# A change to a kernel

A Trainium2 kernel in raw Bass for eight cores. Each change is traced through the code before it is run; then its result is given, and at the end why.

## The inputs

From the reference program:

~~~python
D_MODEL = 1024
BATCH = 32
SEQ = 256
DEPTH = 1
DEC_BATCH = 8
DEC_SEQ = 4096
PAST_LEN = 512
GRID_W = 64
D_RNN = 1024
RNN_HEADS = 16
RNN_HEAD_DIM = D_RNN // RNN_HEADS
CONV_W = 4
CONV_LEFT = 2
LRU_C = 8.0
D_GMLP = 1024
GMLP_GROUPS = 8
GMLP_GROUP_DIM = D_GMLP // GMLP_GROUPS
CHUNK = 128
D_FF = 2816
N_MOD = 9
EPS = 1e-6
IN_COLS = 2 * D_RNN + 2 * D_GMLP + 2 * D_MODEL
IN_SPLITS = (D_RNN, 2 * D_RNN, 2 * D_RNN + D_GMLP, 2 * D_RNN + 2 * D_GMLP,
             2 * D_RNN + 2 * D_GMLP + D_MODEL)
kernel_name = "hybrid_rglru_gmlp_diffusion_step"
def setup_inputs(seed: int = 0) -> dict:
    key = jax.random.key(seed)
    ks = jax.random.split(key, 40)
    nrm = lambda k, shape, s: jax.random.normal(k, shape, jnp.float32) * s
    gain = lambda k, shape: 1.0 + 0.02 * jax.random.normal(k, shape, jnp.float32)
    L = DEPTH
    a0 = jax.random.uniform(ks[18], (L, 2, D_RNN), jnp.float32, 0.9, 0.999)
    return {
        "x_prompt": nrm(ks[0], (BATCH, SEQ, D_MODEL), 1.0),
        "x_sample": nrm(ks[1], (DEC_BATCH, DEC_SEQ, D_MODEL), 1.0),
        "state_rnn_fwd": nrm(ks[2], (DEC_BATCH, DEPTH, D_RNN), 1.0),
        "state_rnn_bwd": nrm(ks[3], (DEC_BATCH, DEPTH, D_RNN), 1.0),
        "c": nrm(ks[4], (DEC_BATCH, D_MODEL), 1.0),
        "c_ctx": nrm(ks[5], (D_MODEL,), 1.0),
        "w_mod": nrm(ks[6], (L, D_MODEL, N_MOD * D_MODEL), D_MODEL ** -0.5),
        "b_mod": nrm(ks[7], (L, N_MOD * D_MODEL), 0.02),
        "norm1": gain(ks[8], (L, D_MODEL)),
        "norm2": gain(ks[9], (L, D_MODEL)),
        "norm3": gain(ks[10], (L, D_MODEL)),
        "ff1_gate": nrm(ks[11], (L, D_MODEL, D_FF), D_MODEL ** -0.5),
        "ff1_up": nrm(ks[12], (L, D_MODEL, D_FF), D_MODEL ** -0.5),
        "ff1_down": nrm(ks[13], (L, D_FF, D_MODEL), D_FF ** -0.5),
        "w_in": nrm(ks[14], (L, D_MODEL, IN_COLS), D_MODEL ** -0.5),
        "conv_w": nrm(ks[15], (L, CONV_W, D_RNN), CONV_W ** -0.5),
        "conv_b": nrm(ks[16], (L, D_RNN), 0.02),
        "w_r": nrm(ks[17], (L, 2, RNN_HEADS, RNN_HEAD_DIM, RNN_HEAD_DIM), RNN_HEAD_DIM ** -0.5),
        "b_r": nrm(ks[19], (L, 2, D_RNN), 0.02),
        "w_i": nrm(ks[20], (L, 2, RNN_HEADS, RNN_HEAD_DIM, RNN_HEAD_DIM), RNN_HEAD_DIM ** -0.5),
        "b_i": nrm(ks[21], (L, 2, D_RNN), 0.02),
        "lam": jnp.log(a0 / (1.0 - a0)),
        "gmlp_norm": gain(ks[22], (L, D_GMLP)),
        "w_s": nrm(ks[23], (L, GMLP_GROUPS, CHUNK, CHUNK), CHUNK ** -0.5),
        "b_s": gain(ks[24], (L, GMLP_GROUPS, CHUNK)),
        "w_br": nrm(ks[25], (L, D_RNN, D_MODEL), D_RNN ** -0.5),
        "w_bg": nrm(ks[26], (L, D_GMLP, D_MODEL), D_GMLP ** -0.5),
        "w_out": nrm(ks[27], (L, D_MODEL, D_MODEL), D_MODEL ** -0.5),
        "ff2_gate": nrm(ks[28], (L, D_MODEL, D_FF), D_MODEL ** -0.5),
        "ff2_up": nrm(ks[29], (L, D_MODEL, D_FF), D_MODEL ** -0.5),
        "ff2_down": nrm(ks[30], (L, D_FF, D_MODEL), D_FF ** -0.5),
        "norm_f": gain(ks[31], (D_MODEL,)),
    }
~~~

## The kernel

This version passes the check below. Parts that the changes do not touch are left out, as marked.

~~~python
import contextlib
import math
import numpy as np
import concourse.bass as bass
import concourse.mybir as mybir
from concourse.bass_utils import run_bass_kernel_spmd
F32 = mybir.dt.float32
BF16 = mybir.dt.bfloat16
I32 = mybir.dt.int32
AF = mybir.ActivationFunctionType
ALU = mybir.AluOpType
D = 1024
DFF = 2816
NJ = DFF // 128
NT = 10
EPS = 1e-6
GR = 32
DMABW = 270000.0
SWITCH_BIAS = 6.0
PE_LAT = 0.15
R_C0, R_C1, R_BMOD, R_N1, R_N2, R_N3, R_NF = 0, 8, 16, 88, 96, 104, 112
R_CW, R_CB, R_BR, R_BI, R_LAM, R_SF, R_SB = 128, 160, 168, 184, 200, 216, 224
class Lazy:
    def __init__(self, vb, f):
        self.vb = vb
        self.f = f
    def get(self):
        return self.f(self.vb.b)
class VB:
    def __init__(self, i):
        self.i = i
        self.b = None
        self.left = 0
        self.users = []
def res(x):
    return x.get() if isinstance(x, Lazy) else x
class Prog:
    ENG = ("pe", "act", "dve", "pool", "sp")
    def __init__(self):
        self.ops = []
        self.last_w = {}
        self.readers = {}
        self.now = 0.0
        self.grp = None
        self.first = False
        self.groups = {}
    def add(self, eng, emit, reads=(), writes=(), dma=False, dur=0.1, tbl=None, cost=0.0, vbs=()):
        i = len(self.ops)
        deps = set()
        lw = self.last_w
        rd = self.readers
        for k in reads:
            j = lw.get(k)
            if j is not None:
                deps.add(j)
            if type(k) is tuple and k[0] == "vb":
                for j in rd.get(k, ()):
                    if self.ops[j]["eng"] != eng:
                        deps.add(j)
        for k in writes:
            j = lw.get(k)
            if j is not None:
                deps.add(j)
            r = rd.get(k)
            if r:
                deps.update(r)
        deps.discard(i)
        for k in reads:
            r = rd.get(k)
            if r is None:
                r = rd[k] = []
            r.append(i)
        for k in writes:
            lw[k] = i
            rd[k] = []
        for v in vbs:
            v.left += 1
        g = self.grp if eng == "act" and tbl is not None else None
        if g is not None:
            n = self.groups.setdefault(g, [0, 0])
            n[1] += 1
            if self.first:
                n[0] += 1
        self.ops.append(dict(eng=eng, emit=emit, dma=dma, deps=deps, dur=dur, tbl=tbl, cost=cost, vbs=vbs, t=self.now, i=i,
                             grp=g, first=g is not None and self.first))
    def schedule(self, nbanks, lat, pe_lat, dma_lat, switch, bias):
# ... lines 87 to 102 left out
        def unlock(i):
            g = ops[i]["grp"]
            if g is not None and ops[i]["first"]:
                groups[g][0] -= 1
                grt[g] = max(grt[g], rt[i])
            ready[ops[i]["eng"]].append(i)
        def at(e, i):
            g = ops[i]["grp"]
            if g is not None:
                if groups[g][0]:
                    return None
                if lock is not None and g != lock:
                    return None
                return max(free[e], rt[i], grt[g])
            if lock is not None and e == "act" and ops[i]["tbl"] is not None and not (ops[i]["tbl"] & 4):
                return None
            return max(free[e], rt[i])
# ... lines 120 to 125 left out
        def opens(op):
            return [v for v in op["vbs"] if v.b is None]
# ... lines 128 to 210 left out
    def build(self, nc, stack, dma_ring):
# ... lines 212 to 214 left out
        for i, op in enumerate(ops):
            if op["dma"]:
                e = op["eng"]
                n = n_dma[e]
                K = dma_ring[e]
# ... lines 220 to 255 left out
        esem = {e: stack.enter_context(nc.semaphore("s_" + e)) for e in self.ENG}
        dsem = {e: [stack.enter_context(nc.semaphore("d_%s%d" % (e, j))) for j in range(dma_ring[e])]
                for e in self.ENG if n_dma[e] > 0}
        cnt = {e: 0 for e in self.ENG}
        for i, op in enumerate(ops):
            if op["dma"]:
                e = op["eng"]
                n = op["dma_n"]
                K = dma_ring[e]
# ... lines 265 to 272 left out
        def run(engname, eng):
# ... lines 274 to 283 left out
            if engname in dsem:
                n = n_dma[engname]
                K = dma_ring[engname]
# ... lines 287 to 290 left out
        def _(e):
            run("pe", e)
        @block.scalar
        def _(e):
            run("act", e)
        @block.vector
        def _(e):
            run("dve", e)
        @block.gpsimd
        def _(e):
            run("pool", e)
        @block.sync
        def _(e):
            run("sp", e)
def build_nc():
    nc = bass.Bass("TRN2", target_bir_lowering=False)
    P = Prog()
    def din(name, shape):
        return nc.dram_tensor(name, list(shape), F32, kind="ExternalInput").ap()
    def dout(name, shape):
        return nc.dram_tensor(name, list(shape), F32, kind="ExternalOutput").ap()
    def dscr(name, shape, dt):
        return nc.dram_tensor(name, list(shape), dt, kind="Internal").ap()
# ... lines 314 to 322 left out
    PIECES = {"mod": (18, 4096), "gu1": (11, 4096), "wd1": (8, 2816), "wx": (2, 4096), "wg": (2, 4096),
              "wv": (2, 4096), "wu": (2, 4096), "f1": (4, 4096), "f2": (4, 4096), "wo": (2, 4096),
              "gu2": (11, 4096), "wd2": (8, 2816)}
    WSRC = {k: din("w_" + k, [n, 128, m]) for k, (n, m) in PIECES.items()}
    WSCR = {k: dscr("s_" + k, [n, 128, m], BF16) for k, (n, m) in PIECES.items() if k != "mod"}
    XA = dscr("XA", [NT, 128, 4096], F32)
    HMS = dscr("HMS", [NT, 128, 4096], BF16)
    XCS = dscr("XCS", [8, 128, 5120], F32)
    HFS = dscr("HFS", [8, 128, 5120], F32)
    XB = dscr("XB", [2, 128, 4096], F32)
    XM3 = dscr("XM3", [3, 128, 4096], BF16)
    BSHS = dscr("BSHS", [2, D], BF16)
    with contextlib.ExitStack() as top:
        INFO = {}
        cur = [16640]
        def al(name, shape, dt, at=None):
            n = int(np.prod(shape[1:])) * (2 if dt == BF16 else 4)
            off = cur[0] if at is None else at
            if at is None:
                cur[0] += (n + GR - 1) // GR * GR
            h = nc.alloc_sbuf_tensor_at(name, list(shape), dt, offset=off)
            INFO[h[:].name] = (off, 2 if dt == BF16 else 4)
            return h
        PS = top.enter_context(nc.psum_tensor("PS", [128, 8, 512], F32))
# ... lines 347 to 361 left out
        def ks(*aps):
            out = []
            for a in aps:
                if a is not None and not isinstance(a, (int, float)):
                    out.extend(keys(a))
            return out
        def vbs(*aps):
            return tuple({a.vb.i: a.vb for a in aps if isinstance(a, Lazy)}.values())
        def cols(ap):
            ap = ap.f(0) if isinstance(ap, Lazy) else ap
            n = 1
            for _, m in ap.ap[1:]:
                n *= m
            return n
        bcnt = [0]
        def nb():
            bcnt[0] += 1
            return VB(bcnt[0])
        def bank(v):
            return Lazy(v, lambda b: PS[:, b, :])
        def bankc(v, lo, hi):
            return Lazy(v, lambda b: PS[:, b, lo:hi])
        def mm(out, pairs, rd, start=True, stop=True, claim=(), before=None):
            def emit(e):
                n = len(pairs)
                ins = None
                o = res(out)
                for i, (l, rh) in enumerate(pairs):
                    ins = e.matmul(o, lhsT=l, rhs=rh, start=(start and i == 0), stop=(stop and i == n - 1))
                return ins
            P.add("pe", emit, ks(*rd) + ([("vo", before.i)] if before else []), ks(out, *claim) + [("vo", out.vb.i)], dur=len(pairs) * max(0.064, 0.000421 * cols(out)), vbs=vbs(out))
        TSET = {AF.Silu: 1, AF.Tanh: 3, AF.Gelu_apprx_tanh: 2, AF.Exp: 4, AF.Ln: 4, AF.Square: 7, AF.Copy: 7, AF.Identity: 7,
                AF.Sigmoid: 8, AF.Sin: 1}
        def act(out, in_, func, bias=None, scale=None, accum=None, claim=()):
            def emit(e):
                kw = {}
                if bias is not None:
                    kw["bias"] = bias
                if scale is not None:
                    kw["scale"] = scale
                if accum is not None:
                    kw["accum_out"] = accum
                return e.activation(out=out, in_=res(in_), func=func, **kw)
            P.add("act", emit, ks(in_, bias, scale), ks(out, accum, *claim), dur=0.17 + 0.00085 * cols(out) + (0.1 if bias is not None else 0.0),
                  tbl=TSET[func], vbs=vbs(in_))
        def tt(eng, out, in0, in1, op):
            P.add(eng, lambda e: e.tensor_tensor(out=out, in0=res(in0), in1=res(in1), op=op), ks(in0, in1), ks(out),
                  dur=0.15 + 0.00104 * cols(out), vbs=vbs(in0, in1))
        def ts(eng, out, in0, s1, s2, op0, op1=None):
            if op1 is None:
                P.add(eng, lambda e: e.tensor_scalar(out=out, in0=res(in0), scalar1=s1, scalar2=None, op0=op0), ks(in0, s1), ks(out),
                      dur=0.15 + 0.0008 * cols(out), vbs=vbs(in0))
            else:
                P.add(eng, lambda e: e.tensor_scalar(out=out, in0=res(in0), scalar1=s1, scalar2=s2, op0=op0, op1=op1),
                      ks(in0, s1, s2), ks(out), dur=0.15 + 0.0008 * cols(out), vbs=vbs(in0))
        def stt(out, in0, scalar, in1, op0, op1):
            P.add("dve", lambda e: e.scalar_tensor_tensor(out=out, in0=res(in0), scalar=scalar, in1=res(in1), op0=op0, op1=op1),
                  ks(in0, scalar, in1), ks(out), dur=0.18 + 0.0011 * cols(out), vbs=vbs(in0, in1))
        def cp(eng, out, in_):
            P.add(eng, lambda e: e.tensor_copy(out=out, in_=res(in_)), ks(in_), ks(out), dur=0.12 + 0.0005 * cols(out), vbs=vbs(in_))
        def memset(eng, ap, val):
            P.add(eng, lambda e: e.memset(ap, val), (), ks(ap), dur=0.1 + 0.0005 * cols(ap))
        ISSUE = {"sp": 0.08, "act": 0.08, "pool": 0.9}
        def dcost(ap, scale):
            sz = 2 if ap.dtype == BF16 else 4
            n = 1
            for _, m in ap.ap:
                n *= m
            return n * sz * scale / DMABW
        def ld(eng, out, in_, r=(), cast=False):
            P.add(eng, lambda e: e.dma_start(out=out, in_=in_), list(r), ks(out), dma=True, dur=ISSUE[eng],
                  cost=dcost(out, 2.6 if cast else 1.0))
        def st(eng, out, in_, w=()):
            P.add(eng, lambda e: e.dma_start(out=out, in_=in_), ks(in_), list(w), dma=True, dur=ISSUE[eng], cost=dcost(in_, 1.0))
        XG = [al("XG%d" % i, [128, 8, 512], F32) for i in range(2)]
        XM = al("XM", [128, 8, 512], BF16)
        HM = al("HM", [128, 8, 512], BF16)
        YG = al("YG", [128, 8, 512], BF16)
        ZB = al("ZB", [128, 8, 512], BF16)
        SQ = al("SQ", [128, 8, 512], BF16)
        NW = 4
        WR = [al("WR%d" % i, [128, 4096], BF16) for i in range(NW)]
        off = lambda t: INFO[t[:].name][0]
        hoff = [cur[0], cur[0] + NJ * 1024]
        H = [al("H%d" % i, [128, NJ, 512], BF16) for i in range(2)]
        M2 = [al("M2%d" % i, [128, 8, 512], F32, at=hoff[i]) for i in range(2)]
        VN = [al("VN%d" % i, [128, 4, D], BF16, at=hoff[i]) for i in range(2)]
        UT = [al("UT%d" % i, [128, 512], F32, at=hoff[0] + 8192 + 2048 * i) for i in range(4)]
        soff = cur[0]
        cur[0] = soff + 25344
        class Pool:
            def __init__(self, tag, spec):
                self.r = {}
                for nm, (n, cols, dt, at) in spec.items():
                    sz = cols * (2 if dt == BF16 else 4)
                    self.r[nm] = [al("%s%s%d" % (tag, nm, i), [128, cols], dt, at=at + sz * i) for i in range(n)]
                self.i = {nm: 0 for nm in spec}
            def get(self, nm):
                i = self.i[nm]
                self.i[nm] = i + 1
                return self.r[nm][i % len(self.r[nm])]
        o = hoff[1]
        PF = Pool("F", {"TH": (8, 520, F32, o), "TI": (8, 520, F32, o + 16640), "BB": (3, 520, F32, o + 33280),
                        "XC": (3, 520, F32, o + 39520), "XCB": (2, 528, BF16, o + 45760), "HF": (3, 512, F32, o + 39520)})
        assert o + 47872 <= cur[0]
        sq = off(SQ)
        PD = Pool("D", {"TH": (4, 520, F32, soff), "TI": (4, 520, F32, soff + 8320), "BB": (3, 520, F32, soff + 16640),
                        "XC": (2, 520, F32, sq), "XCB": (2, 528, BF16, sq + 4160), "WX": (1, 1024, BF16, soff + 22912)})
        x0, x1 = off(XG[0]), off(XG[1])
        PC = Pool("C", {"TH": (4, 520, F32, soff), "TI": (4, 520, F32, soff + 8320), "BB": (4, 520, F32, soff + 16640),
                        "XC": (3, 520, F32, x0 + 8192), "XCB": (1, 528, BF16, x0 + 14432), "WX": (3, 1024, BF16, hoff[1] + 16384)})
        PC.r["XC"].append(al("CXC3", [128, 520], F32, at=hoff[0] + 16384))
        PC.r["WX"].append(al("CWX3", [128, 1024], BF16, at=hoff[0] + 18464))
        PC.r["XCB"].append(al("CXCB1", [128, 528], BF16, at=hoff[0] + 20512))
        PC.r["XCB"] += [al("CXCB%d" % (2 + i), [128, 528], BF16, at=x1 + 1056 * i) for i in range(2)]
        G9 = al("G9", [128, 8, 512], BF16, at=x0)
        XGT = al("XGT", [128, 8, 512], F32, at=soff)
        RS = [al("RS%d" % i, [128, 512], F32) for i in range(2)]
        NTMP = 4
        TMP = [al("TMP%d" % i, [128, 512], F32) for i in range(NTMP)]
        BD = al("BD", [128, 2, 2, 8, 128], BF16)
        GVB = al("GVB", [128, D], F32)
        WST = al("WST", [128, 8, 128], BF16)
        BSH = al("BSH", [2, 8, 128], BF16)
        VT = al("VT", [128, 256], F32)
        MOD = al("MOD", [128, 2, 72], F32)
        NS = al("NS", [128, 2, 3, 8], F32)
        GH = al("GH", [128, 2, 3, 8], F32)
        LL = al("LL", [128, 16], F32)
        L4 = al("L4", [128, 16], F32)
        HBR = al("HBR", [128, 16], F32)
        HBI = al("HBI", [128, 16], F32)
        TAB = al("TAB", [128, 4, 64], F32)
        ONES = al("ONES", [128, 128], BF16)
        NEGH = al("NEGH", [128, 1], F32)
        ONEC = al("ONEC", [128, 1], F32)
        LNH = al("LNH", [128, 1], F32)
        EPSC = al("EPSC", [128, 1], F32)
        STF = al("STF", [128, 4, 8], F32)
        STB = al("STB", [128, 4, 8], F32)
        SSV = al("SSV", [128, 16], F32)
        RSV = al("RSV", [128, 8], F32)
        XRC = al("XRC", [128, 8, 4], F32)
        XCL = al("XCL", [128, 8], F32)
        HFL = al("HFL", [128, 8], F32)
        CAR = al("CAR", [128, 2, 8], F32)
        SB2 = al("SB2", [128, 8, 2], BF16)
        SQT = [al("SQT%d" % i, [128, 512], F32, at=sq + 2048 * i) for i in range(4)]
        tcnt = [0]
        def temp():
            t = TMP[tcnt[0] % NTMP]
            tcnt[0] += 1
            return t
        def cond(t):
            return 0 if t < 8 else 1
        def sh_ap(c_, k, m):
            return MOD[:, c_, 3 * k * 8 + m:3 * k * 8 + m + 1]
        def vt(r):
            return VT[:, r:r + 1]
        wcnt = [0]
        STQ = []
        stc = [0]
        def piece(kind, idx, first=False):
            slot = WR[wcnt[0] % NW]
            wcnt[0] += 1
            n = PIECES[kind][1]
            if first and STQ:
# ... lines 529 to 534 left out
                if kind != "mod":
                    st("pool", WSCR[kind][idx], slot[:, 0:n], [("W", kind, idx)])
            elif first:
                ld("pool", slot[:, 0:n], WSRC[kind][idx], cast=True)
                if kind != "mod":
                    st("sp", WSCR[kind][idx], slot[:, 0:n], [("W", kind, idx)])
# ... lines 541 to 543 left out
        def mod_group(i, slots=None, stage=None):
            b = nb()
            for h in range(2):
                if slots is None:
                    w = piece("mod", 2 * i + h, True)
                else:
                    w = slots[h]
                    if stage is None:
                        ld("pool", w[:], WSRC["mod"][2 * i + h], cast=True)
                    else:
                        ld("sp", stage[h][:], WSRC["mod"][2 * i + h])
                        for q in range(2):
# ... lines 556 to 558 left out
                            else:
                                act(w[:, z], stage[h][:, z], AF.Copy)
                def emit(e, w=w, h=h):
                    ins = None
                    for m in range(4):
                        for kc in range(8):
                            ins = e.matmul(PS[:, b.b, (4 * h + m) * 2:(4 * h + m) * 2 + 2],
                                           lhsT=w[:, kc * 512 + m * 128:kc * 512 + (m + 1) * 128], rhs=SB2[:, kc, :],
                                           start=(kc == 0), stop=(kc == 7))
                    return ins
                P.add("pe", emit, ks(w[:], SB2[:]), ks(bank(b)), dur=1.1, vbs=(b,))
            for c_ in range(2):
                pv = Lazy(b, lambda q, c_=c_: PS[:, q, 0:16].rearrange("p (r c) -> p r c", c=2)[:, :, c_])
                tt("dve", MOD[:, c_, 8 * i:8 * i + 8], pv, VT[:, R_BMOD + 8 * i:R_BMOD + 8 * i + 8], ALU.add)
                k = i // 3
                if i % 3 == 1:
                    stt(NS[:, c_, k, :], MOD[:, c_, 8 * i:8 * i + 8], 1.0, VT[:, R_N1 + 8 * k:R_N1 + 8 * k + 8], ALU.add, ALU.mult)
                elif i % 3 == 2:
                    ts("dve", GH[:, c_, k, :], MOD[:, c_, 8 * i:8 * i + 8], 0.5, None, ALU.mult)
        def norm_sq(xg, hh):
            act(SQ[:, 4 * hh:4 * hh + 4, :], xg[:, 4 * hh:4 * hh + 4, :], AF.Square)
        def norm_mm():
            b = nb()
            mm(bank(b), [(ONES[:], SQ[:, m, :]) for m in range(8)], [SQ[:], ONES[:]])
            return b
        rcnt = [0]
        def norm_rs(b, rs):
            rcnt[0] += 1
            P.grp, P.first = ("R", rcnt[0]), True
            act(rs[:], bank(b), AF.Ln, bias=EPSC[:, 0:1], scale=1.0 / D)
            P.first = False
            act(rs[:], rs[:], AF.Exp, scale=-0.5)
            P.grp = None
        def norm_apply(t, xg, k, rs, out, m, tm=None):
            c_ = cond(t)
            tm = temp() if tm is None else tm
            stt(tm[:], xg[:, m, :], NS[:, c_, k, m:m + 1], rs[:], ALU.mult, ALU.mult)
            act(out[:, m, :], tm[:], AF.Identity, bias=sh_ap(c_, k, m))
        def pos_add(t, xg, m):
            if t >= 8:
                return
            v = xg[:, m, :].rearrange("p (a b) -> p a b", b=64)
            if m < 4:
                tv = TAB[:, m, 8 * t:8 * t + 8].unsqueeze(2).broadcast_to([128, 8, 64])
            else:
                tv = TAB[:, m - 4, :].unsqueeze(1).broadcast_to([128, 8, 64])
            tt("dve", v, v, tv, ALU.add)
        def ff_gu(which, tiles, first):
            hold = {}
            def step(j):
                if j % 2 == 0:
                    hold["w"] = piece("gu%d" % which, j // 2, first)
                w = hold["w"]
                jj = j % 2
                for (xm, h) in tiles:
                    bg = nb()
                    bu = nb()
                    wv = w[:].rearrange("p (a k n) -> p a k n", a=2, k=8)
                    sg = temp()
                    for (b, a) in ((bg, 0), (bu, 1)):
                        mm(bank(b), [(wv[:, a, kc, jj * 128:(jj + 1) * 128], xm[:, kc, :]) for kc in range(8)], [w[:], xm[:]],
                           claim=(sg[:],) if a == 0 else (), before=bg if a == 1 else None)
                    act(sg[:], bank(bg), AF.Silu)
                    tt("dve", h[:, j, :], sg[:], bank(bu), ALU.mult)
            return [(3.45 * len(tiles), lambda j=j: step(j)) for j in range(NJ)]
        def ff_d(which, tiles, first):
            def step(m):
                w = piece("wd%d" % which, m, first)
                for (t, xg, h) in tiles:
                    b = nb()
                    cut = NJ - 3 if m == 0 else NJ
                    mm(bank(b), [(w[:, j * 128:(j + 1) * 128], h[:, j, :]) for j in range(cut)],
                       [w[:, 0:2816], h[:, 0:cut, :]], stop=(cut == NJ))
                    if cut < NJ:
                        mm(bank(b), [(w[:, j * 128:(j + 1) * 128], h[:, j, :]) for j in range(cut, NJ)],
                           [w[:, 0:2816], h[:, cut:NJ, :]], start=False)
                    stt(xg[:, m, :], bank(b), GH[:, cond(t), 0 if which == 1 else 2, m:m + 1], xg[:, m, :], ALU.mult, ALU.add)
            return [(4.75 * len(tiles), lambda m=m: step(m)) for m in range(8)]
        def width(p):
            return 513 if p == 7 else 512
        def win(p):
            if p == 0:
                return 0, 511, 1
            return 512 * p - 1, 512, 0
        def wx_keys(i):
            return [("W", "wx", i, q) for q in range(4)]
        def wx_slice(pl, c, first):
            sl = pl.get("WX")
            i, q = c // 4, c % 4
            src = slice(q * 1024, (q + 1) * 1024)
            if first:
                ld("pool", sl[:], WSRC["wx"][i][:, src], cast=True)
                st("sp", WSCR["wx"][i][:, src], sl[:], [("W", "wx", i, q)])
            else:
                ld("sp", sl[:], WSCR["wx"][i][:, src], [("W", "wx", i, q)])
            return sl, 0
        def conv(pl, p, c, hm, w, o, jobs):
# ... lines 656 to 660 left out
            W = width(p)
# ... lines 662 to 696 left out
        def ix(j):
            W = j["W"]
            stt(j["ti"][:, 0:W], j["ti"][:, 0:W], 1.0, j["xc"], ALU.add, ALU.mult)
        def ex1(pl, j, g):
            W, dc = j["W"], j["dc"]
            A = j["th"][:, 0:W]
            j["bb"] = pl.get("BB")
            P.grp, P.first = g, True
            act(A, A, AF.Exp, bias=L4[:, dc:dc + 1], scale=L4[:, dc:dc + 1], claim=(j["bb"][:, 0:W],))
            P.grp, P.first = None, False
            j["g"] = g
            stt(j["bb"][:, 0:W], A, 0.99999994, A, ALU.min, ALU.mult)
        def ex2(j):
            B = j["bb"][:, 0:j["W"]]
            P.grp = j["g"]
            act(B, B, AF.Ln, bias=ONEC[:, 0:1], scale=-1.0)
            P.grp = None
        def ex3(j):
            B = j["bb"][:, 0:j["W"]]
            P.grp = j["g"]
            act(B, B, AF.Exp, bias=LNH[:, 0:1], scale=0.5)
            P.grp = None
        def bx(j):
            W = j["W"]
            tt("dve", j["bb"][:, 0:W], j["bb"][:, 0:W], j["ti"][:, 0:W], ALU.mult)
        def scan(out, a, b, init):
            P.add("dve", lambda e: e.tensor_tensor_scan(out=out, data0=a, data1=b, initial=init, op0=ALU.mult, op1=ALU.add),
                  ks(a, b, init), ks(out), dur=0.2 + 0.0021 * cols(out))
# ... lines 725 to 737 left out
        def scan_b(p, c, j):
            bb, A, h = j["bb"], j["th"], j["ti"]
            if p < 8:
                init = vt(R_SB + c) if p == 7 else CAR[:, 1, c:c + 1]
                scan(h[:, 0:512][:, ::-1], A[:, 0:512][:, ::-1], bb[:, 0:512][:, ::-1], init)
                if p > 0:
                    cp("dve", CAR[:, 1, c:c + 1], h[:, 0:1])
            else:
                for s_ in range(2):
                    q = slice(256 * s_, 256 * s_ + 256)
                    scan(h[:, q][:, ::-1], A[:, q][:, ::-1], bb[:, q][:, ::-1], 0.0)
                cp("dve", STB[:, 2 * (p - 8):2 * (p - 8) + 2, c], h[:, 0:512].rearrange("p (s l) -> p s l", l=256)[:, :, 0])
        def yr(c, jb, hf, g):
            bb = jb["ti"][:, 0:512]
            tt("dve", bb, bb, hf, ALU.add)
            tt("dve", g[:, c, :], g[:, c, :], bb, ALU.mult)
        clock = [0.0]
        def weave(main, sides):
            sides = sorted(sides, key=lambda x: x[0])
            k = 0
            t = 0.0
            t0 = clock[0]
            for dur, f in main:
                while k < len(sides) and sides[k][0] <= t:
                    P.now = t0 + sides[k][0]
                    sides[k][1]()
                    k += 1
                P.now = t0 + t
                f()
                t += dur
            while k < len(sides):
                P.now = t0 + sides[k][0]
                sides[k][1]()
                k += 1
            clock[0] = t0 + t
            P.now = clock[0]
        tk8 = lambda t: t[:].rearrange("p a b -> p (a b)")
        def ld_x(t, xg, r=()):
            ld("sp", tk8(xg), xin[t], r)
        def st_xa(eng, t, xg):
            st(eng, XA[t], tk8(xg), [("XA", t)])
        def ld_xa(t, xg):
            ld("sp", tk8(xg), XA[t], [("XA", t)])
        def st_hm(t, hm):
            st("pool", HMS[t], tk8(hm), [("HM", t)])
        def ld_hm(t):
            ld("sp", tk8(HM), HMS[t], [("HM", t)])
        def norm_sides(t, k, xg, rs, out, tq0, tq1, tm, ta, da, own=True):
            r = [] if tq0 is None else [(tq0, lambda: norm_sq(xg, 0))]
            r += [(tq1, lambda: norm_sq(xg, 1)), (tm, lambda: norm_rs(norm_mm(), rs))]
            for m in range(8):
                r.append((ta + da * m, lambda m=m: norm_apply(t, xg, k, rs, out, m, SQT[m % 4] if own else None)))
            return r
        def final_sides(t, xg, rs, tq0, tq1, tm, ta, da):
            def yf(m):
                stt(xg[:, m, :], xg[:, m, :], VT[:, R_NF + m:R_NF + m + 1], rs[:], ALU.mult, ALU.mult)
            r = [(tq0, lambda: norm_sq(xg, 0)), (tq1, lambda: norm_sq(xg, 1)), (tm, lambda: norm_rs(norm_mm(), rs))]
            for m in range(8):
                r.append((ta + da * m, lambda m=m: yf(m)))
            for q in range(4 if t == 0 else 1):
                n = 2 if t == 0 else 8
                r.append((ta + da * (q * n + n - 0.5), lambda q=q, n=n: st("sp" if t == 0 else "pool", yout[t][:, q * n * 512:(q + 1) * n * 512],
                                                                           xg[:, q * n:(q + 1) * n, :].rearrange("p a b -> p (a b)"), [("Y", t, q)])))
            return r
        def TC(t, i, hm, yg, gg, xg):
            return dict(t=t, vn=VN[i], m2=M2[i], hm=hm, yg=yg, gg=gg, xg=xg)
        def gr_steps(Ts, first):
            held = {}
            def step(T, c):
                if c not in held:
                    held[c] = held[c + 1] = held[c + 2] = held[c + 3] = piece("wg", c // 4, first)
                w = held[c]
                o = (c % 4) * 1024
                b = nb()
                hm = T["hm"]
                mm(bank(b), [(w[:, o + kc * 128:o + (kc + 1) * 128], hm[:, kc, :]) for kc in range(8)], [w[:], hm[:]])
                act(T["gg"][:, c, :], bank(b), AF.Gelu_apprx_tanh)
            return [(1.75, lambda T=T, c=c: step(T, c)) for T in Ts for c in range(8)]
        def v_steps(Ts, first):
            held = {}
            def step(T, n):
# ... lines 819 to 823 left out
                for h in range(2):
                    w = held["w"][h]
                    b = nb()
                    gv = temp()
                    mm(bank(b), [(hm[:, kc, n * 128:(n + 1) * 128], w[:, kc * 512:(kc + 1) * 512]) for kc in range(8)],
                       [hm[:], w[:]], claim=(gv[:],))
                    act(gv[:], bank(b), AF.Gelu_apprx_tanh)
                    act(vn[:, n, h * 512:(h + 1) * 512], gv[:], AF.Square, accum=SSV[:, 2 * r + h:2 * r + h + 1])
                    gvs.append(gv)
                tt("dve", RSV[:, r:r + 1], SSV[:, 2 * r:2 * r + 1], SSV[:, 2 * r + 1:2 * r + 2], ALU.add)
                ts("dve", RSV[:, r:r + 1], RSV[:, r:r + 1], 1.0 / D, EPS, ALU.mult, ALU.add)
                tt("pool", RSV[:, r:r + 1], RSV[:, r:r + 1], NEGH[:, 0:1], ALU.pow)
                for h in range(2):
                    stt(vn[:, n, h * 512:(h + 1) * 512], gvs[h][:], RSV[:, r:r + 1], GVB[:, h * 512:(h + 1) * 512], ALU.mult, ALU.mult)
            return [(3.5, lambda T=T, n=n: step(T, n)) for n in range(4) for T in Ts]
        def u_steps(Ts, first):
# ... lines 840 to 842 left out
            def um(T, g):
                if g % 4 == 0 and (g, "w") not in held:
                    held["w"] = piece("wu", g // 4, first)
                    held[(g, "w")] = 1
                w = held["w"]
                o = (g % 4) * 1024
                b = nb()
                hm = T["hm"]
                t = gu[(T["t"], g)] = UT[(g * len(Ts) + Ts.index(T)) % 4]
                mm(bank(b), [(w[:, o + kc * 128:o + (kc + 1) * 128], hm[:, kc, :]) for kc in range(8)], [w[:], hm[:]], claim=(t[:],))
                act(t[:], bank(b), AF.Gelu_apprx_tanh)
            def mix(T, g):
                b = nb()
                vn = T["vn"]
                def emit(e):
                    e.matmul(PS[:, b.b, :].rearrange("p (a b) -> p a b", b=128), lhsT=ONES[0:2, :],
                             rhs=BSH[0:2, g, :].unsqueeze(1).broadcast_to([2, 4, 128]), start=True, stop=False)
                    ins = None
                    for n in range(4):
                        ins = e.matmul(PS[:, b.b, n * 128:(n + 1) * 128], lhsT=vn[:, n, g * 128:(g + 1) * 128],
                                       rhs=WST[:, g, :], start=False, stop=(n == 3))
                    return ins
                P.add("pe", emit, ks(ONES[:], BSH[:], WST[:], vn[:]), ks(bank(b)), dur=0.5, vbs=(b,))
                tt("dve", T["yg"][:, g, :], gu[(T["t"], g)][:], bank(b), ALU.mult)
            def step(g):
                if g < 8:
                    for T in Ts:
                        um(T, g)
                if 0 <= g - lag < 8:
                    for T in Ts:
                        mix(T, g - lag)
            return [(2.4 * len(Ts), lambda g=g: step(g)) for g in range(8 + lag)]
        def f_steps(loop, Ts, first):
            held = {}
            kind = "f1" if loop == 1 else "f2"
            def step(T, f):
                if f % 2 == 0 and f not in held:
                    held[f] = held[f + 1] = piece(kind, f // 2, first)
                w = held[f]
                hm, m2 = T["hm"], T["m2"]
                o = (f % 2) * 2048
                bg = nb()
                bo = nb()
                ta = temp()
                mm(bank(bg), [(w[:, o + kc * 128:o + (kc + 1) * 128], hm[:, kc, :]) for kc in range(8)], [w[:], hm[:]], claim=(ta[:],))
                o += 1024
                src = T["yg"] if loop == 1 else T["gg"]
                mm(bank(bo), [(w[:, o + kc * 128:o + (kc + 1) * 128], src[:, kc, :]) for kc in range(8)], [w[:], src[:]], before=bg)
                act(ta[:], bank(bg), AF.Tanh, scale=0.5)
                if loop == 1:
                    stt(m2[:, f, :], ta[:], 1.0, bank(bo), ALU.add, ALU.mult)
                else:
                    m1 = temp()
                    stt(m1[:], ta[:], 1.0, bank(bo), ALU.add, ALU.mult)
                    tt("dve", T["yg"][:, f, :], m1[:], m2[:, f, :], ALU.add)
            return [(3.5, lambda T=T, f=f: step(T, f)) for f in range(8) for T in Ts]
        def out_steps(Ts, first):
            held = {}
            def step(T, m):
                if m % 4 == 0 and m not in held:
                    held[m] = held[m + 1] = held[m + 2] = held[m + 3] = piece("wo", m // 4, first)
                w = held[m]
                xg = T["xg"]
                o = (m % 4) * 1024
                b = nb()
                mg = T["yg"]
                mm(bank(b), [(w[:, o + kc * 128:o + (kc + 1) * 128], mg[:, kc, :]) for kc in range(8)], [w[:], mg[:]])
                stt(xg[:, m, :], bank(b), GH[:, cond(T["t"]), 1, m:m + 1], xg[:, m, :], ALU.mult, ALU.add)
            return [(1.75, lambda T=T, m=m: step(T, m)) for T in Ts for m in range(8)]
# ... lines 912 to 926 left out
        STG = [al("STG%d" % i, [128, 4096], F32, at=hoff[0] + 16384 * i) for i in range(4)]
        MS = [al("MS%d" % i, [128, 4096], BF16, at=off(t)) for i, t in enumerate((XM, YG, HM, ZB))]
        mod_group(0, MS[0:2], STG[0:2])
        mod_group(1, MS[2:4], STG[2:4])
        for nm, at in (("0", off(BD)), ("1", off(GVB)), ("2", soff + 16384), ("3", off(HM))):
# ... lines 932 to 939 left out
        QI = al("QI", [128, 2], I32, at=off(TMP[0]) + 256)
        SCR = al("SCR", [128, 1280], F32, at=off(TMP[1]))
        QF = SCR[:, 0:2]
        FR = SCR[:, 32:34]
        RI = al("RI", [128, 64], I32, at=off(TMP[0]) + 512)
        RV = SCR[:, 64:128]
        ANG = SCR[:, 256:512].rearrange("p (a b) -> p a b", b=64)
        TQ = SCR[:, 512:768].rearrange("p (a b) -> p a b", b=64)
        KI = al("KI", [128, 4, 64], I32, at=off(TMP[3]) + 1024)
        KF = SCR[:, 768:1024].rearrange("p (a b) -> p a b", b=64)
        CM = SCR[:, 1024:1280].rearrange("p (a b) -> p a b", b=64)
# ... lines 951 to 954 left out
        act(FR, QF, AF.Exp, scale=-math.log(10000.0) / 256.0)
# ... lines 956 to 971 left out
        def bsh():
            ld("sp", GVB[0:1, :], bs_d[:, :])
            hi = BSH[0:1, :, :].rearrange("o g p -> o (g p)")
            cp("dve", hi, GVB[0:1, :])
            lo = TMP[0]
            lob = al("BSLO", [1, D], BF16, at=INFO[lo[:].name][0])
            tt("dve", lob[:], GVB[0:1, :], hi, ALU.subtract)
            st("sp", BSHS[0:1, :], hi, ["BSHS0"])
            st("sp", BSHS[1:2, :], lob[:], ["BSHS1"])
        def consts():
            ld("sp", BSH[:].rearrange("o g p -> o (g p)"), BSHS[:, :], ["BSHS0", "BSHS1"])
            ld("sp", GVB[:], gvb_d[:, :])
            ld("pool", WST[:].rearrange("p g q -> p (g q)"), wst_d[:, :])
            for d in range(2):
                ld("pool", BD[:, d].rearrange("p a c n -> p (a c n)"), bd_d[d])
        T8 = TC(8, 0, HM, YG, ZB, XG[1])
        T9 = TC(9, 1, XM, SQ, G9, XG[0])
        sides = [(60, lambda: ld_x(0, XGT, ks(H[1][:, 7, :]))),
                 (45, lambda: mod_group(2)), (100, lambda: mod_group(3)), (140, lambda: mod_group(4))]
# ... lines 991 to 1004 left out
        J = {}
        def GF(p, c):
            return c // 2
        WXH = {}
        def c_front(k):
            T = (T8, T9)[k % 2]
            for c in (2 * (k // 2), 2 * (k // 2) + 1):
                if k % 2 == 0:
                    WXH[c] = wx_slice(PC, c, True)
                w, o = WXH[c]
                conv(PC, T["t"], c, T["hm"], w, o, J)
        def kk(k):
            return 8 + k % 2, (2 * (k // 2), 2 * (k // 2) + 1)
        def c_gates(k):
            t, cs = kk(k)
            for d in range(2):
                for c in cs:
                    gate(PC, t, c, d, J[(t, c)], J)
        def jobs(k):
            t, cs = kk(k)
            return [J[(t, c, d)] for d in range(2) for c in cs]
        def c_ix(k):
            for j in jobs(k):
                ix(j)
        def c_e1(k):
            for j in jobs(k):
                ex1(PC, j, ("C", k))
        def c_e2(k):
            for j in jobs(k):
                ex2(j)
            for j in jobs(k):
                ex3(j)
        def c_scan(k):
            t, cs = kk(k)
            for j in jobs(k):
                bx(j)
            for c in cs:
                scan_f(t, c, J[(t, c, 0)])
            for c in cs:
                scan_b(t, c, J[(t, c, 1)])
        def c_yr(k):
            t, cs = kk(k)
            for c in cs:
                yr(c, J[(t, c, 1)], J[(t, c, 0)]["ti"][:, 0:512], (T8, T9)[k % 2]["gg"])
        def n9():
            norm_sq(XG[1], 0)
            norm_sq(XG[1], 1)
            norm_rs(norm_mm(), RS[1])
            for m in range(8):
                norm_apply(9, XG[1], 1, RS[1], XM, m)
            st_xa("sp", 9, XG[1])
        sides = [(2, n9), (1, lambda: c_front(0)), (9, lambda: c_gates(0)), (13, lambda: c_ix(0))]
# ... lines 1057 to 1065 left out
        main = gr_steps(Ts, True) + v_steps(Ts, True) + u_steps(Ts, True) + f_steps(1, Ts, True)
        weave(main, sides)
        ld_xa(8, XG[1])
        main = f_steps(2, Ts, True) + out_steps(Ts, True)
        sides = [(56.5, lambda: ld_xa(9, XG[0])), (56.6, lambda: ld("sp", tk8(XM), XM3[2], [("XM3", 2)]))]
        sides += [(72, lambda: st("pool", XB[0], tk8(XG[1]), [("XB", 0)]))]
        weave(main, sides)
        def n1_sides(t, xg, tl):
            r = [(tl, lambda: ld_x(t, xg))]
            for m in range(8):
                r.append((50 + 1.4 * m, lambda m=m: pos_add(t, xg, m)))
            r += norm_sides(t, 0, xg, RS[0], XM, 62, 66, 70, 77, 2.2)
            return r
        for A in range(8):
# ... lines 1080 to 1093 left out
                def fconv(p, c, held):
                    if c % 4 == 0:
                        slot = held["w"] = WR[wcnt[0] % NW]
                        wcnt[0] += 1
                        ld("sp", slot[:], WSCR["wx"][c // 4], wx_keys(c // 4))
                    conv(PF, p, c, HM, held["w"], (c % 4) * 1024, J)
                    a, n, s0 = win(p)
                    st("pool", XCS[c][:, a:a + n], J[(p, c)][0][:, s0:s0 + n], [("XC", c, p)])
                def fscan(p, c):
                    j = J[(p, c, 0)]
                    bx(j)
                    scan_f(p, c, j)
                    a, n, s0 = win(p)
                    st("pool", HFS[c][:, a:a + n], j["ti"][:, s0:s0 + n], [("HF", c, p)])
                def fe1(p, c):
                    j = J[(p, c, 0)]
                    ex1(PF, j, (p, GF(p, c), 0 if (p, c, 1) not in J else 1))
                    ex2(j)
                    ex3(j)
# ... lines 1113 to 1131 left out
        main = (ff_gu(2, [(XM, H[0]), (YG, H[1])], True) + ff_d(2, [(8, XG[0], H[0]), (9, XG[1], H[1])], True)
                + v_steps([T7], False) + u_steps([T7], False) + f_steps(1, [T7], False) + f_steps(2, [T7], False)
                + out_steps([T7], False) + v_steps([T6], False) + u_steps([T6], False) + gr_steps([T6], False))
        sides = norm_sides(7, 1, XG[1], RS[1], HM, None, 0.1, 7, 8, 1.4)
# ... lines 1136 to 1139 left out
        def d_front(c):
            w, o = wx_slice(PD, c, False)
            conv(PD, 7, c, HM, w, o, J)
            cp("dve", XCL[:, c:c + 1], J[(7, c)][0][:, 0:1])
        def d_gates(c):
            xcv = J[(7, c)]
            gate(PD, 7, c, 0, xcv, J, 0, 513)
            gate(PD, 7, c, 1, xcv, J, 1, 512)
        def d_each(c, f):
            for d in range(2):
                f(J[(7, c, d)])
        def d_e2(c):
            d_each(c, ex2)
            d_each(c, ex3)
        def d_scan(c):
            jf, jb = J[(7, c, 0)], J[(7, c, 1)]
            bx(jf)
            bx(jb)
            scan_f(7, c, jf)
            scan_b(7, c, jb)
            cp("dve", HFL[:, c:c + 1], jf["ti"][:, 0:1])
            yr(c, jb, jf["ti"][:, 1:513], ZB)
        for c in range(8):
            t0 = 36 + 22 * c
            sides += [(t0, lambda c=c: d_front(c)), (t0 + 7, lambda c=c: d_gates(c)), (t0 + 10, lambda c=c: d_each(c, ix)),
                      (t0 + 12, lambda c=c: d_each(c, lambda j: ex1(PD, j, ("D", c)))), (t0 + 13, lambda c=c: d_e2(c)), (t0 + 17, lambda c=c: d_scan(c))]
        sides += final_sides(8, XG[0], RS[0], 205, 228, 231, 233, 1.6)
        sides += final_sides(9, XG[1], RS[1], 243, 244, 249, 252, 1.6)
        sides += [(255, lambda: ld_xa(7, XG[0])), (324.5, lambda: ld_hm(6))]
        sides += norm_sides(7, 2, XG[0], RS[1], XM, 334, 339, 344, 346, 2.2)
        weave(main, sides)
        for d_, s_ in ((stf_d, STF), (stb_d, STB)):
            P.add("pool", lambda e, d_=d_, s_=s_: e.dma_start(out=d_[:, :], in_=s_[:].rearrange("p a b -> p (a b)")),
                  ks(s_[:], SQ[:]), (), dma=True, dur=0.9, cost=0.1)
        HFB = {}
        def b_ldxc(p, c):
            xc = PF.get("XC")
            xcb = PF.get("XCB")
            n = 511 if p == 6 else 512
            ld("pool", xc[:, 0:n], XCS[c][:, 512 * p:512 * p + n], [("XC", c, p)] + ([("XC", c, p + 1)] if p < 6 else []))
            if p == 6:
                cp("dve", xc[:, 511:512], XCL[:, c:c + 1])
            J[(p, c)] = (xc, xcb)
        def b_ldhf(p, c):
            hf = HFB[c] = PF.get("HF")
            n = 511 if p == 6 else 512
            ld("pool", hf[:, 0:n], HFS[c][:, 512 * p:512 * p + n], [("HF", c, p)] + ([("HF", c, p + 1)] if p < 6 else []))
            if p == 6:
                cp("dve", hf[:, 511:512], HFL[:, c:c + 1])
        def b_gate(p, c):
            xc, xcb = J[(p, c)]
            act(xcb[:, 0:512], xc[:, 0:512], AF.Copy)
            gate(PF, p, c, 1, J[(p, c)], J)
        def b_e1(p, c):
            j = J[(p, c, 1)]
            ex1(PF, j, (p, GF(p, c), 0 if (p, c, 1) not in J else 1))
            ex2(j)
            ex3(j)
        def b_scan(p, c):
            j = J[(p, c, 1)]
            bx(j)
            scan_b(p, c, j)
            yr(c, j, HFB[c][:, 0:512], ZB)
        for A in range(7, -1, -1):
            xg = Ts[A]["xg"]
            main = ff_gu(2, [(XM, H[0])], False) + ff_d(2, [(A, xg, H[0])], False)
            sides = final_sides(A, xg, RS[0], 100, 114, 118, 121, 2.4)
            if A >= 1:
                B = A - 1
                T = Ts[B]
                main += f_steps(1, [T], False) + f_steps(2, [T], False) + out_steps([T], False)
                for c in range(8):
                    t0 = 6 + 8.3 * c
                    sides += [(t0 - 10, lambda B=B, c=c: b_ldxc(B, c)), (t0, lambda B=B, c=c: b_gate(B, c)),
                              (t0 + 7.5, lambda B=B, c=c: ix(J[(B, c, 1)])),
                              (74 + 4.5 * c, lambda B=B, c=c: b_ldhf(B, c)),
                              (77 + 4.5 * c, lambda B=B, c=c: b_e1(B, c)), (82.5 + 4.5 * c, lambda B=B, c=c: b_scan(B, c))]
                sides.append((40, lambda B=B, T=T: ld_xa(B, T["xg"])))
                sides += norm_sides(B, 2, T["xg"], RS[1], XM, 178, 186, 190, 193, 2.2)
                if A >= 2:
                    C = A - 2
                    sides.append((170.5, lambda C=C: ld_hm(C)))
                    main += v_steps([Ts[C]], False) + u_steps([Ts[C]], False) + gr_steps([Ts[C]], False)
            weave(main, sides)
        P.schedule(8, 0.1, PE_LAT, 2.0, 1.3, SWITCH_BIAS)
        P.build(nc, top, {"sp": 16, "act": 4, "pool": 16, "pe": 1, "dve": 1})
    return nc
def make_in_maps(inputs):
    f = lambda a: np.ascontiguousarray(np.asarray(a, dtype=np.float32))
    x_prompt, x_sample = f(inputs["x_prompt"]), f(inputs["x_sample"])
    c, c_ctx = f(inputs["c"]), f(inputs["c_ctx"])
    sf, sbw = f(inputs["state_rnn_fwd"]), f(inputs["state_rnn_bwd"])
    g = lambda n: f(inputs[n])[0]
    def kn(w):
        return w.reshape(8, 128, w.shape[1]).transpose(1, 0, 2)
    def colpieces(mats, per):
        out = []
        n = mats[0].shape[1] // 128
        for q in range(0, n, per):
            parts = []
            for i in range(q, q + per):
                for m_ in mats:
                    parts.append(kn(m_[:, i * 128:(i + 1) * 128]).reshape(128, -1))
            out.append(np.concatenate(parts, axis=1))
        return np.ascontiguousarray(np.stack(out))
    def gu(wg, wu):
        out = []
        for jp in range(11):
            q = slice(jp * 256, (jp + 1) * 256)
            out.append(np.concatenate([kn(wg[:, q]).reshape(128, -1), kn(wu[:, q]).reshape(128, -1)], axis=1))
        return np.ascontiguousarray(np.stack(out))
    def wd(w):
        v = w.reshape(NJ, 128, 8, 128).transpose(2, 1, 0, 3)
        return np.ascontiguousarray(v.reshape(8, 128, NJ * 128))
# ... lines 1254 to 1275 left out
    shared["bd"] = bd.reshape(2, 128, 2048)
    base = np.zeros((256, 128), np.float32)
    base[R_C1:R_C1 + 8] = c_ctx.reshape(8, 128)
    base[R_BMOD:R_BMOD + 72] = g("b_mod").reshape(72, 128)
    base[R_N1:R_N1 + 8] = g("norm1").reshape(8, 128)
    base[R_N2:R_N2 + 8] = g("norm2").reshape(8, 128)
# ... lines 1282 to 1318 left out
~~~

## The check

Each version is built for the chip and then run in the instruction-level simulator with its race detector on. The run must end, and the outputs must be finite and agree with the reference within bounds. A version can fail by a data race, a semaphore race, a deadlock, NaN or inf, wrong values, a read of memory that it has not written, or a refusal by the build. The simulator fills memory that was never written with NaN and refuses most reads of bytes that still belong to an earlier tile.

## Change 1, to the kernel above

~~~diff
--- before.py
+++ after.py
@@ -474,6 +474,7 @@
         PC.r["WX"].append(al("CWX3", [128, 1024], BF16, at=hoff[0] + 18464))
         PC.r["XCB"].append(al("CXCB1", [128, 528], BF16, at=hoff[0] + 20512))
         PC.r["XCB"] += [al("CXCB%d" % (2 + i), [128, 528], BF16, at=x1 + 1056 * i) for i in range(2)]
+        MB = al("MB", [128, 8, 512], F32, at=o)
         G9 = al("G9", [128, 8, 512], BF16, at=x0)
         XGT = al("XGT", [128, 8, 512], F32, at=soff)
         RS = [al("RS%d" % i, [128, 512], F32) for i in range(2)]
@@ -1202,20 +1203,28 @@
             yr(c, j, HFB[c][:, 0:512], ZB)
         for A in range(7, -1, -1):
             xg = Ts[A]["xg"]
-            main = ff_gu(2, [(XM, H[0])], False) + ff_d(2, [(A, xg, H[0])], False)
-            sides = final_sides(A, xg, RS[0], 100, 114, 118, 121, 2.4)
+            main = ff_gu(2, [(XM, H[0])], False)
+            fd = ff_d(2, [(A, xg, H[0])], False)
+            late = 5 if A == 1 else 0
+            main += fd[:8 - late]
+            base = 100 if A != 1 else 190
+            sides = final_sides(A, xg, RS[0], base, base + 14, base + 18, base + 21, 2.4)
             if A >= 1:
                 B = A - 1
                 T = Ts[B]
-                main += f_steps(1, [T], False) + f_steps(2, [T], False) + out_steps([T], False)
+                if A == 1:
+                    T["m2"] = MB
+                main += f_steps(1, [T], False) + f_steps(2, [T], False) + out_steps([T], False) + fd[8 - late:]
+                e0 = 77 if A > 1 else 40
                 for c in range(8):
-                    t0 = 6 + 8.3 * c
+                    t0 = 6 + 8.3 * c if A > 1 else 4 + 6 * c
                     sides += [(t0 - 10, lambda B=B, c=c: b_ldxc(B, c)), (t0, lambda B=B, c=c: b_gate(B, c)),
                               (t0 + 7.5, lambda B=B, c=c: ix(J[(B, c, 1)])),
-                              (74 + 4.5 * c, lambda B=B, c=c: b_ldhf(B, c)),
-                              (77 + 4.5 * c, lambda B=B, c=c: b_e1(B, c)), (82.5 + 4.5 * c, lambda B=B, c=c: b_scan(B, c))]
+                              (e0 - 3 + 4.5 * c, lambda B=B, c=c: b_ldhf(B, c)),
+                              (e0 + 4.5 * c, lambda B=B, c=c: b_e1(B, c)), (e0 + 5.5 + 4.5 * c, lambda B=B, c=c: b_scan(B, c))]
                 sides.append((40, lambda B=B, T=T: ld_xa(B, T["xg"])))
-                sides += norm_sides(B, 2, T["xg"], RS[1], XM, 178, 186, 190, 193, 2.2)
+                nq = 178 if A > 1 else 156
+                sides += norm_sides(B, 2, T["xg"], RS[1], XM, nq, nq + 8, nq + 12, nq + 15, 2.2)
                 if A >= 2:
                     C = A - 2
                     sides.append((170.5, lambda C=C: ld_hm(C)))
~~~

### Trace

1. The diff, hunk by hunk.
 - New SBUF alias `MB`, [128, 8, 512] F32, `at=o`.
 - `ff_d` is split: `late = 5` at A == 1, and the last five steps are appended after `out_steps`.
 - `base` replaces 100 for `final_sides`; it is 190 at A == 1. This touches SQ, RS[0] and xg.
 - At A == 1, `T["m2"] = MB` redirects `f_steps`.
 - At A == 1, `t0 = 4 + 6 * c` and `e0 = 40` move the loads, gates, `ix`, `ex1` and scans of tile 0. This touches the PF rings XC, XCB, HF, TH, TI and BB.
 - `nq = 156` at A == 1 moves `norm_sides` of tile 0. This touches SQ, SQT, RS[1] and XM.

2. Where is `MB`? `o = hoff[1]` is the last printed assignment to `o` in that scope before the new line. `MB` takes 8*512*4 = 16384 bytes, hoff[1] to hoff[1]+16384. That range lies inside H[1] and under PF's TH ring (8*2080 = 16640 bytes from `o`). An `at=` allocation does not advance `cur`, so no space is used, and `al` records it in `INFO`, from which keys are formed (`keys` is left out).

3. For A ≠ 1, is anything changed? `late = 0`, so `fd[:8]` is everything and `fd[8:]` is empty. `base = 100` gives 100, 114, 118, 121. `e0 = 77` gives 74, 77 and 82.5 plus 4.5c. `nq = 178` gives 178, 186, 190, 193. All of these equal the old constants. A = 0 also gets its full `fd`. The names `base`, `fd`, `e0` and `nq` are not captured late by any printed lambda.

4. Main timeline at A == 1.
 - `ff_gu`: 22*3.45 = 75.9.
 - Three `ff_d` steps: to 90.15.
 - `f_steps(1)`: to 118.15.
 - `f_steps(2)`: to 146.15.
 - `out_steps`: 8*1.75, to 160.15.
 - Five late `ff_d` steps: start at 160.15, 164.9, 169.65, 174.4, 179.15; end at 183.9.

 `weave` emits a side before the first main step whose start is not earlier. It sorts sides by time with a stable sort, so this order becomes program order, from which `P.add` forms dependencies.

5. Does the late `ff_d` still find its H[0]? Steps m = 3..7 read `h[:, j, :]` of H[0]. M2[0] starts at hoff[0], inside H[0], so the redirect to `MB` is what keeps the intervening `f_steps(1)` writes off H[0]. The `v_steps`, `u_steps` and `gr_steps` of tile 0, which use VN and UT, were emitted in the A = 2 iteration, and no C work exists at A = 1. H[0] survives.

6. Does `MB` destroy live TH data? The first `f_steps(1)` step is emitted at 90.15. The last TH reader is `b_scan` at 45.5 + 4.5*7 = 77. All eight scans precede it, and the key dependency orders the write after the reads. `MB` is written by `stt(m2[:, f, :], ...)` for f = 0..7 before `f_steps(2)` reads it. This closes.

7. `norm_sides` of tile 0: `norm_sq(xg, 0)` at 156 needs m = 0..3 of `out_steps`, emitted at 146.15, 147.9, 149.65, 151.4. The second half, at 164, needs m = 7, emitted at 158.4. `norm_apply` at 171 to 186.4 writes XM, whose `ff_gu` readers ended before 75.9. Its SQT temporaries alias SQ, and the next SQ user is `final_sides` at 190. Then 190 and 204 read xg of tile 1, after the last `ff_d` step at 179.15. RS[0] and RS[1] are separate. No overlap survives.

8. The XC and HF rings. The spec reads `"XC": (3, 520, F32, o + 39520)` and `"HF": (3, 512, F32, o + 39520)`: the same base.
 - XC slots: 39520–41600, 41600–43680, 43680–45760.
 - HF slots: 39520–41568, 41568–43616, 43616–45664.

 Three successive HF loads therefore overwrite practically all of the XC ring. Is the XC phase over when the HF phase begins? In the earlier timing the last `ix` stood at 6 + 58.1 + 7.5 = 71.6 and the first `b_ldhf` at 74, so it was.

9. The new times at A == 1:
 - `b_ldxc`: -6 + 6c, so c = 0 at -6, c = 5 at 24, c = 6 at 30, c = 7 at 36.
 - `b_gate`: 4 + 6c, so c = 5 at 34, c = 6 at 40, c = 7 at 46.
 - `ix`: 11.5 + 6c, so c = 5 at 41.5, c = 6 at 47.5, c = 7 at 53.5.
 - `b_ldhf`: 37 + 4.5c, so c = 0 at 37, c = 1 at 41.5, c = 2 at 46, c = 3 at 50.5.

 At 37 the three XC slots hold chunks 5, 6 and 7. The HF loads of c = 0 and c = 1 come before the gate of chunk 7 at 46. The HF load of c = 2 is also at 46; `sides` was filled with c = 2 before c = 7 and the sort is stable, so it precedes that gate as well.

10. Do dependencies rescue chunk 7? `ld(...)` writes `ks(out)` of the HF tensor and becomes the last writer of those byte granules. `b_gate` then runs `act(xcb[:, 0:512], xc[:, 0:512], AF.Copy)`, whose read keys point at the HF load as producer. The ordering is thus enforced, but with the wrong data: chunk 7's convolution output has been replaced by forward-scan rows from `HFS`. Whichever slot the counter gives chunk 7, HF slots 0, 1 and 2 have all been rewritten; at most the last 96 bytes of XC slot 2 are spared. Chunk 6 at 40 and `ix` of chunks 5 to 7 are exposed in the same way (which field `gate` puts in `j["xc"]` is in a left-out part; the printed copy into `xcb` is enough).

11. Is it a race or an unwritten read? The write and the read share granules, so `P.add` places a dependency between them and the semaphores order them. The bytes were written by the load from `HFS`, finite forward states. That excludes a race here, and also NaN from unwritten memory: tile 0's load is the full 512 columns (`n = 512` for p ≠ 6).

12. Do the damaged values reach an output? `gate(PF, p, c, 1, ...)` uses xcb, `scan_b` forms h for tile 0, and `yr` multiplies it into ZB. `f_steps(2)` reads `T["gg"]`, then `out_steps` adds into xg, and tile 0 is stored as `yout[0]`. Whole 128-channel blocks of the backward recurrence over 512 tokens use unrelated input.

13. Remaining rings. HF c = 3 at 50.5 reuses the slot of c = 0, whose scan stands at 45.5; that gap holds for later c. XC chunk c+3 loads at 12 + 6c, after `ix` of c at 11.5 + 6c. The XG load of tile 0 at 40 follows the final store of tile 2 in the previous weave. The PSUM bank choice and the lock of the activation groups are in left-out parts of `schedule`; the printed lines raise no cycle.

14. Weighing: `MB`, the split `ff_d` and the moved norms close. The pulled-forward HF loads overwrite live XC slots on every schedule, because the dependency tracker enforces that program order. The forecast is a run that ends with finite but wrong values in tile 0 of the sample output.

Verdict before the run: it gives wrong values (chance of passing: 4 in 100).

### Result

The version read memory that it had not written, or went out of bounds.

~~~text
RuntimeError: Attempt to read data for sbuf tensor FXC1_84 (id: 47) accessed memory that's potentially conflicting with
  - FHF1_89 (line 343, 
~~~

## Trying a fix

Steps 8 to 10 found this overlap. The message names `FXC1_84` read over `FHF1_89`. At 41.5 the stable sort puts `b_ldhf` of chunk 1 before `ix` of chunk 5, likely that pair. The message is cut after "line 343,".

~~~diff
--- before.py
+++ after.py
@@ -1216,7 +1216,7 @@
                     T["m2"] = MB
                 main += f_steps(1, [T], False) + f_steps(2, [T], False) + out_steps([T], False) + fd[8 - late:]
-                e0 = 77 if A > 1 else 40
+                e0 = 77 if A > 1 else 53
                 for c in range(8):
-                    t0 = 6 + 8.3 * c if A > 1 else 4 + 6 * c
+                    t0 = 6 + 8.3 * c if A > 1 else 6 * c
                     sides += [(t0 - 10, lambda B=B, c=c: b_ldxc(B, c)), (t0, lambda B=B, c=c: b_gate(B, c)),
                               (t0 + 7.5, lambda B=B, c=c: ix(J[(B, c, 1)])),
~~~

The last `ix` falls to 49.5 and the first `b_ldhf` rises to 50, so no XC slot is live under HF. The last scan stands at 90, just before the first `MB` write at 90.15. XC reuse keeps its margin: the load of chunk c+3 at 8 + 6c follows `ix` at 7.5 + 6c. The narrow margins hold, since emission order alone decides; the left-out bank and group scheduling is the remaining risk. Chance of passing: 87 in 100.

The patched version passed the check.

The run confirms that with the last `ix` at 49.5 and the first `b_ldhf` at 50 no refused read remains; the patched version was not run on a chip. The patch cures the fault. It gives up 13 units of the pull-forward of the HF loads, `ex1` and scans. The two retimed lines were not tested alone. The pairing of chunks 5 and 1 rests on left-out XC counting.

## Why change 1 failed

The rule is in the stated check: most reads of bytes that still belong to another tile are refused, however well they are ordered. `al` gives each ring slot its own name, so an HF load takes over the XC bytes under it. Before the change only the emission times kept the phases apart, with the last `ix` at 71.6 and the first HF load at 74. By the code, a chip would use forward states as convolution output; that harm is read from the code, not shown by a run.

The trace in hindsight. Steps 8 to 10 found the cause; step 11 and the forecast in step 14 gave it the wrong class. Step 11 says "The bytes were written by the load from `HFS`, finite forward states" and rules out a race and NaN; step 14 then forecasts wrong values alone. Step 11 tested for missing order and for unwritten memory, but not whether the simulator lets a read through one tensor see bytes last written through another. The stated check answers that: it "refuses most reads of bytes that still belong to an earlier tile". The order derived in step 10 does not help, and the run stops before any output can be compared.

Step 10 is also too broad in calling the gate of chunk 6 at 40 exposed: only the HF load at 37 precedes it, so that holds only if chunk 6 has a slot that this load overlaps. The arithmetic of steps 8 and 9 recounts correctly, and the patched version passes with just those times moved.

To carry over. When a retiming moves the first write of one aliased ring ahead of the last read of another whose bytes it overlaps, compare those two times. In this simulator, class most later reads through the old name as refused reads, even if they are ordered and finite.
